# Encoder layer: gMLP, RWKV and mLSTM mixers, then routed top-four experts

A Trainium2 kernel in raw Bass, and a series of changes to it. Each change is traced through the code, then its result is given.

The kernel mixes 256 tokens of width 1024 through three groups of heads, projects them with `w_out`, normalizes, routes each token to four of 32 experts, and normalizes again. The sync engine streams weights into `ring` slots and spare areas of `pool_t`, and the tensor engine multiplies into eight PSUM banks. In the expert loop a 0/1 matrix `sel` gathers up to 64 token rows into `bank[7]`; they are copied to `xsr`, transposed into `xs`, multiplied with `exp_w1` into `bank[4]` and `bank[5]`, gated into `hr`, transposed into `hT`, and multiplied with `exp_w2` into `bank[6]`. A pass covers all 32 experts, and `npass` passes cover experts with more than 64 tokens. In that loop each hand-over between engines is a semaphore whose wait value is computed from the iteration number `it`, or from `turn` for the weight areas that even and odd experts hold apart.

## The kernel

This version passes the check below. Parts that the changes do not touch are left out, as marked.

~~~python
import numpy as np
import concourse.bass as bass
from concourse import mybir
from contextlib import ExitStack
P = 128
D = 1024
S = 256
KD = D // P
NCH = S // P
HD = 64
RH = 6
RW = RH * HD
NP = RH // 2
GW = 256
NE = 32
TOPK = 4
SLOTS = 64
AHEAD = 8
MAXPASS = S // SLOTS
F = 1024
R0 = 512
M0 = R0 + 3 * RW + 256
PIN = M0 + 4 * RW + 24
LEVELS = (2, 4, 8, 16, 32, 64)
KAPPA = float(np.exp(-0.5))
ALPHA = 2.0 ** 0.25
LN_EPS = 1e-5
GN_EPS = 64e-5
BIG = 1e30
C_ID, C_BONE = 0, 128
C_MASK2 = 256
C_GM = C_MASK2 + 512
C_X2 = C_GM + 2 * len(LEVELS) * P
C_HSEL = C_X2 + 2 * P
C_SELM = C_HSEL + 2
C_ONES = C_SELM + RH * P
C_IOTA = C_ONES + P
NCONST = C_IOTA + P
# ... lines 39 to 62 left out
ROWS = {}
# ... lines 64 to 68 left out
NROWS = _n
T_TILES = ([("C", 0, "v", 2), ("C", 128, "wa", 0), ("C", 256, "gd", 0)]
# ... lines 71 to 73 left out
MU_COL = {"r": 0, "k": 3, "v": 6, "wa": 9, "gd": 10}
NR = 11
NT = len(T_TILES)
PIECES = {"C": (R0 + 1024, 384, 2), "A": (R0, 512, 3), "B": (R0 + 512, 512, 4), "D": (M0, 512, 5),
          "E": (M0 + 512, 256, 0), "F": (M0 + 768, 384, 1), "G": (M0 + 1152, 408, 0), "H": (0, 512, 1)}
FILLS = ((0, 2, 0), (0, 3, 1), (1, 2, 0), (1, 3, 1), (0, 0, 2), (0, 1, 0), (1, 0, 2), (1, 1, 0))
OUT_ORDER = ((0, 1), (5, 6), (7, 2), (3, 4))
TOK_TILES = [(p, c) for p in "FGH" for c in range(NCH)]
def encoder_kernel(nc, t, out, dbg=None):
    f32 = mybir.dt.float32
    i32 = mybir.dt.int32
    ALU = mybir.AluOpType
    ACT = mybir.ActivationFunctionType
    X = mybir.AxisListType.X
    ctx = ExitStack()
    with ctx:
        def sem(name):
            return ctx.enter_context(nc.semaphore(name))
        SLOT = 4096
        ring = ctx.enter_context(nc.sbuf_tensor("ring", [P, 6 * SLOT], f32))
        POOLN = 28620
        pool_t = ctx.enter_context(nc.sbuf_tensor("pool", [P, POOLN], f32))
        bank = [ctx.enter_context(nc.psum_tensor(f"bank{i}", [P, 512], f32)) for i in range(8)]
        npass_i = ctx.enter_context(nc.sbuf_tensor("npass_i", [P, 1], i32))
        top = [0]
        def carve(n):
            o = top[0]
            top[0] += n
            assert top[0] <= POOLN, top[0]
            return o
        def view(o, *shape):
            n = int(np.prod(shape))
            a = pool_t[:, o:o + n]
            names = "abcd"[:len(shape)]
            if len(shape) == 1:
                return a
            return a.rearrange(f"p ({' '.join(names)}) -> p {' '.join(names)}",
                               **{k: v for k, v in zip(names[1:], shape[1:])})
        def rview(slot, o, *shape):
            n = int(np.prod(shape))
            a = ring[:, slot * SLOT + o:slot * SLOT + o + n]
            names = "abcd"[:len(shape)]
            if len(shape) == 1:
                return a
            return a.rearrange(f"p ({' '.join(names)}) -> p {' '.join(names)}",
                               **{k: v for k, v in zip(names[1:], shape[1:])})
        def pview(b, o, *shape):
            n = int(np.prod(shape))
            a = bank[b][:, o:o + n]
            names = "abcd"[:len(shape)]
            if len(shape) == 1:
                return a
            return a.rearrange(f"p ({' '.join(names)}) -> p {' '.join(names)}",
                               **{k: v for k, v in zip(names[1:], shape[1:])})
        def spread(a, n):
            return a.unsqueeze(len(a.shape)).broadcast_to(list(a.shape) + [n])
# ... lines 130 to 208 left out
        kds = rview(4, 3584, S)
        ar_ = [rview(5, 1024 * b, 2, NCH, 2, P) for b in range(2)]
        ktz = [rview(5, 2048 + 512 * h, 2, NCH, P) for h in range(2)]
        btz = [rview(5, 3072 + 512 * h, 2, NCH, P) for h in range(2)]
        wout = [rview(h, 0, KD, 512) for h in range(2)]
        ln4 = view(o_s, 4, D)
        top[0] = o_m
        rw = view(carve(KD * NE), KD, NE)
        rb = view(carve(NE), NE)
        lg = view(carve(NCH * NE), NCH, NE)
        mx = view(carve(NCH * 8), NCH, 8)
        mgt = view(carve(NCH * NE), NCH, NE)
        meq = view(carve(NCH * NE), NCH, NE)
        mcum = view(carve(NCH * NE), NCH, NE)
        msk = view(carve(NCH * NE), NCH, NE)
        gates = view(carve(NCH * NE), NCH, NE)
        al_id = view(carve(P), P)
        posm = view(carve(NCH * (NE * MAXPASS + 1)), NCH, NE * MAXPASS + 1)
        gatex = view(carve(NCH * (NE * MAXPASS + 1)), NCH, NE * MAXPASS + 1)
        small = view(carve(32), 32)
        bias = view(carve(F), F)
        hot = view(carve(NE * MAXPASS + 1), NE * MAXPASS + 1)
        sel = view(carve(NCH * SLOTS), NCH, SLOTS)
        esel = view(carve(SLOTS), SLOTS)
        gsel = view(carve(NCH * P), NCH, P)
        xsr = view(carve(512), 512)
        xs = view(carve(512), 4, P)
        gT = view(carve(S), S)
        hr = view(carve(512), 512)
        ur = view(carve(512), 512)
        sg = view(carve(512), 512)
# ... lines 240 to 244 left out
        w1s = [rview(q, 0, 2, 2 * F) for q in range(4)]
        w2s = [rview(4 + h, 0, 4, D) for h in range(2)]
        assert top[0] + SLOT <= POOLN
        w1x = [view(o, 2, 2 * F) for o in (top[0], o_s, o_xT)]
        ident = cst[:, C_ID:C_ID + P]
        bones = cst[:, C_BONE:C_BONE + P]
        ones = cst[:, C_ONES:C_ONES + P]
        hsel = cst[:, C_HSEL:C_HSEL + 2]
        def mask2(d):
            return cst[:, C_MASK2 + 256 * d:C_MASK2 + 256 * d + 256]
        def tri(d, inclusive):
            o = C_MASK2 + 256 * d + P * inclusive
            return cst[:, o:o + P]
        def gmask(d, n):
            o = C_GM + (d * len(LEVELS) + n) * P
            return cst[:, o:o + P]
        def par(name, i):
            return pcol[:, ROWS[name] + i:ROWS[name] + i + 1]
        LNO = {"gg": (0, GW), "gb": (GW, GW), "rg": (2 * GW, RW), "rb": (2 * GW + RW, RW),
               "mg": (2 * GW + 2 * RW, RW)}
# ... lines 265 to 340 left out
        s_moe = sem("routing_ready")
        s_slot = [sem(f"slot{q}_loaded") for q in range(6)]
        s_slotx = [sem(f"odd_slot{q}_loaded") for q in range(3)]
        s_sel = sem("selection_ready")
        s_gath = sem("tokens_gathered")
        s_xs = sem("tokens_evacuated")
        s_gts = sem("gate_selection_transposed")
        s_gtev = sem("gate_selection_evacuated")
        s_w1 = sem("w1_piece_used")
        s_gsum = sem("gate_half_summed")
        s_hg = sem("gate_half_ready")
        s_hs = sem("gate_sigmoid_done")
        s_ht = sem("hidden_ready")
        s_w2 = sem("w2_piece_used")
        s_yev = sem("expert_out_evacuated")
        s_xsr = sem("token_rows_evacuated")
        s_all = sem("all_experts_combined")
        s_out = sem("out_stored")
        s_fin = sem("x2_ready")
# ... lines 360 to 371 left out
        s_msk_c = sem("masks_loaded")
        s_bias = sem("expert_biases_loaded")
        s_late2 = sem("ln2_loaded")
        s_bev = sem("bonus_sums_read")
# ... lines 376 to 378 left out
        s_std2 = sem("row_deviations_ready")
        s_al = sem("scaled_identity_ready")
        s_esel = sem("expert_row_selector_ready")
        s_esu = sem("expert_row_selector_used")
        s_dch = sem("dve_step")
        s_ach = sem("act_step")
        s_pch = sem("pool_step")
        w_in = t["w_in"][0].rearrange("(k p) n -> p k n", p=P)
        w_out = t["w_out"][0].rearrange("(k p) n -> p k n", p=P)
        ew1 = t["exp_w1"][0].rearrange("e (q p j) n -> e q p j n", p=P, j=2)
        ew2 = t["exp_w2"][0].rearrange("e (q p j) n -> e q p j n", p=P, j=4)
        x_d = t["x"][0].rearrange("(c p) d -> p c d", p=P)
        out_d = out[0].rearrange("(c p) d -> p c d", p=P)
        def row_bc(a):
            return a.unsqueeze(0).broadcast_to([P, a.shape[0]])
        block = ctx.enter_context(nc.Block())
        NPAR = 11
        @block.sync
        def _(sp):
            def load_piece(p):
                c0, n, slot = PIECES[p]
                sp.dma_start(rview(slot, 0, KD, n), w_in[:, :, c0:c0 + n]).then_inc(s_piece[p], 16)
# ... lines 401 to 410 left out
            load_piece("G")
            sp.wait_ge(s_proj, NT + 2)
            load_piece("H")
            sp.wait_ge(s_proj, NT + 4)
            sp.dma_start(wout[0], w_out[:, :, 0:512]).then_inc(s_wout, 16)
            sp.wait_ge(s_proj, NT + 6)
            sp.dma_start(wout[1], w_out[:, :, 512:1024]).then_inc(s_wout, 16)
            def load_slot(e, q, odd):
                if q < 4:
                    src = ew1[e][q]
                    if q < 3 and odd:
                        sp.dma_start(w1x[q], src).then_inc(s_slotx[q], 16)
                    else:
                        sp.dma_start(w1s[q], src).then_inc(s_slot[q], 16)
                else:
                    sp.dma_start(w2s[q - 4], ew2[e][q - 4]).then_inc(s_slot[q], 16)
            def first_parts(e, it, odd):
                for q in range(3):
                    sp.wait_ge(s_w1, it * 4 + (q - 7))
                    load_slot(e, q, odd)
            def last_parts(e, it):
                sp.wait_ge(s_w1, it * 4)
                load_slot(e, 3, False)
                for q in range(4, 6):
                    sp.wait_ge(s_w2, it * 2 + (q - 5))
                    load_slot(e, q, False)
            def from_second(it0):
                with sp.Fori(0, AHEAD // 2) as e2:
                    for odd in range(2):
                        e = e2 * 2 + odd
                        first_parts(e + 2, it0 + e + 2, odd)
                        last_parts(e + 1, it0 + e + 1)
                last_parts(AHEAD + 1, it0 + (AHEAD + 1))
                with sp.Fori(AHEAD // 2, NE // 2 - 1) as e2:
                    for odd in range(2):
                        e = e2 * 2 + odd
                        first_parts(e + 2, it0 + e + 2, odd)
                        last_parts(e + 2, it0 + e + 2)
            sp.wait_ge(s_ot, NP)
            for q in (2, 3, 5):
                load_slot(0, q, False)
            sp.wait_ge(s_grp, 7)
            for i, name in enumerate(("ln1_g", "ln1_b")):
                sp.dma_start(ln4[:, i], row_bc(t[name][0])).then_inc(s_late, 16)
            sp.dma_start(rw, t["router_w"][0].rearrange("(k p) e -> p k e", p=P)).then_inc(s_late, 16)
            sp.dma_start(rb, row_bc(t["router_b"][0])).then_inc(s_late, 16)
            for g in range(2):
                sp.dma_start(bias[NE * g:NE * g + NE], t["exp_b1"][0][:, F * g:F * g + F]).then_inc(s_bias, 16)
            sp.dma_start(bias[2 * NE:3 * NE], t["exp_b2"][0]).then_inc(s_bias, 16)
            load_slot(0, 4, False)
            load_slot(1, 0, True)
            sp.wait_ge(s_mix, 4)
            for q in (0, 1):
                load_slot(0, q, False)
            sp.wait_ge(s_x1, NCH)
            load_slot(1, 1, True)
            sp.wait_ge(s_lg, 1)
            load_slot(1, 2, True)
            from_second(0)
            sp.wait_ge(s_moe, 2)
            npass = sp.value_load(npass_i[0:1, 0:1], min_val=1, max_val=MAXPASS)
            with sp.If(npass > 1):
                with sp.Fori(1, npass) as p:
                    first_parts(0, p * NE, False)
                    last_parts(0, p * NE)
                    first_parts(1, p * NE + 1, True)
# ... lines 477 to 485 left out
        def _(act):
            A = nc.scalar.activation
# ... lines 488 to 490 left out
            rows = [("mu0", t["rwkv_mu"][0, 0:1]), ("mu1", t["rwkv_mu"][0, 1:2]), ("w0", t["rwkv_w0"][0]),
                    ("a0", t["rwkv_a0"][0]), ("kk", t["rwkv_k_k"]), ("ka", t["rwkv_k_a"]),
                    ("rk", t["rwkv_r_k"].rearrange("l h d -> l (h d)")), ("cw", t["mlstm_conv_w"][0]),
                    ("cb", t["mlstm_conv_b"]), ("bs", t["gmlp_bs"][0])]
            for name, src in rows:
                n = src.shape[0] * src.shape[1] // P
                act.dma_start(prow[ROWS[name]:ROWS[name] + n, :],
                              src.rearrange("a (n p) -> (a n) p", p=P)).then_inc(s_par, 16)
            act.dma_start(wsraw, t["gmlp_ws"][0].rearrange("h p q -> p h q")).then_inc(s_par, 16)
            act.dma_start(lora2[0:64], t["rwkv_w2"][0].rearrange("d r c -> r d c")).then_inc(s_small, 16)
# ... lines 501 to 520 left out
            def z_sigmoids(pt):
                act.wait_ge(s_z, pt + 1)
                b = 4 + 2 * (pt % 2)
                for d in range(2):
                    A(sigw[:, pt, d], bank[b][:, S * d:S * d + S], ACT.Sigmoid, bias=par("w0", 3 * d + pt))
                    last = A(icl[:, pt, d], bank[b + 1][:, S * d:S * d + S], ACT.Sigmoid,
                             bias=par("a0", 3 * d + pt))
                last.then_inc(s_sig, 1)
# ... lines 529 to 564 left out
            def inv_root(which):
                roots[0] += 1
                act.wait_ge(s_var, roots[0])
                v = stat[which][1]
                A(v, v, ACT.Ln).then_inc(s_ach, 1)
                achain[0] += 1
                act.wait_ge(s_ach, achain[0])
                A(v, v, ACT.Exp, scale=-0.5).then_inc(s_std, 1)
            def key_scales(pt):
                if pt:
                    act.wait_ge(s_bon, pt)
                A(rrk, rT[:, pt], ACT.Copy, scale=par("rk", pt))
                A(kka, kT[:, pt], ACT.Copy, scale=par("ka", pt)).then_inc(s_ksc, 1)
            def decay_exps(pt):
                act.wait_ge(s_rel, pt + 1)
                A(e_inv, srel, ACT.Exp, scale=KAPPA)
                A(e_inc, srel, ACT.Exp, scale=-KAPPA)
                A(gam[:, pt % 2], gam[:, pt % 2], ACT.Exp, scale=-KAPPA)
                A(s_exc, s_exc, ACT.Exp, scale=-KAPPA).then_inc(s_exp, 1)
# ... lines 584 to 591 left out
            act.wait_ge(s_ach, 1)
            A(row1[0:6], row1[0:6], ACT.Ln, bias=1.0).then_inc(s_gact, 1)
            def factors(h):
                act.wait_ge(s_arg, h + 1)
                A(ebuf, ebuf, ACT.Exp, scale=-1.0).then_inc(s_de, 1)
# ... lines 597 to 653 left out
            def wide_root(n):
                act.wait_ge(s_var2, n)
                v = mvar[:, (n - 1) % 2, 1:2]
                achain[0] += 1
                A(v, v, ACT.Ln).then_inc(s_ach, 1)
                act.wait_ge(s_ach, achain[0])
                A(v, v, ACT.Exp, scale=-0.5).then_inc(s_std2, 1)
# ... lines 661 to 669 left out
            act.wait_ge(s_gath, 1)
            A(xsr, bank[7][:, :], ACT.Copy).then_inc(s_xsr, 1)
            act.wait_ge(s_gtr2, 1)
            A(xs, pview(7, 0, 4, P), ACT.Copy).then_inc(s_xs, 1)
            act.wait_ge(s_moe, 2)
            npass = act.value_load(npass_i[0:1, 0:1], min_val=1, max_val=MAXPASS)
            with act.Fori(0, npass) as p:
                with act.Fori(0, NE) as e:
                    it = p * NE + e
                    act.wait_ge(s_gts, it + 1)
                    A(gT, bank[6][:, 0:S], ACT.Copy).then_inc(s_gtev, 1)
                    act.wait_ge(s_hg, it + 1)
                    A(sg, hr, ACT.Sigmoid, scale=1.702).then_inc(s_hs, 1)
                    act.wait_ge(s_gath, it + 2)
                    A(xsr, bank[7][:, :], ACT.Copy).then_inc(s_xsr, 1)
                    act.wait_ge(s_htr, it + 1)
                    A(hT, pview(4, 0, 4, P), ACT.Copy).then_inc(s_htev, 1)
                    act.wait_ge(s_gtr2, it + 2)
                    A(xs, pview(7, 0, 4, P), ACT.Copy).then_inc(s_xs, 1)
                    act.wait_ge(s_w2, it * 2 + 2)
                    A(ysb, bank[6][:, :], ACT.Copy).then_inc(s_yev, 1)
# ... lines 691 to 693 left out
        def _(pe):
# ... lines 695 to 711 left out
            def piece_ready(p):
                if p not in loaded:
                    pe.wait_ge(s_piece[p], 16)
                    loaded.append(p)
            def bank_free(i):
                if i >= 4:
                    if i - 4 < NT:
                        pe.wait_ge(s_shift, i - 3)
                    else:
                        pe.wait_ge(s_base, i - 3)
            def t_tile(i):
                p, col, _, _ = T_TILES[i]
                piece_ready(p)
                bank_free(i)
                w = rview(PIECES[p][2], 0, KD, PIECES[p][1])
                for k in range(KD):
                    last = mm(bank[i % 4][:, 0:S], w[:, k, col:col + P], xT[:, k], start=(k == 0), stop=(k == KD - 1))
                last.then_inc(s_proj, 1)
# ... lines 730 to 787 left out
            def m_rows(h):
                if h:
                    pe.wait_ge(s_pt, h)
                for d in range(2):
                    last = mm(bank[3][:, S * d:S * d + S], cst[0:RH, C_SELM + P * h:C_SELM + P * h + P],
                              row1[0:RH, d], start=True, stop=True)
                last.then_inc(s_mb, 1)
            def scores(h):
                pe.wait_ge(s_arg, h + 1)
                hp = slice(HD * (h % 2), HD * (h % 2) + HD)
                for sc in range(NCH):
                    last = mm(bank[3][:, S * sc:S * sc + S], qk[hp, 3 + h // 2, P * sc:P * sc + P], qk[hp, h // 2],
                              start=True, stop=True)
                last.then_inc(s_sc, 1)
# ... lines 802 to 813 left out
            def gate_cols():
                pe.wait_ge(s_grow, 2)
                for kind, r in ((0, row3), (1, row0)):
                    for d in range(2):
                        for c in range(NCH):
                            i = 12 * (2 * kind + d) + RH * c
                            tr(bank[7][:, i:i + RH], r[0:RH, d, P * c:P * c + P], ident[0:RH, 0:RH])
            def scans_turned(pt):
                pe.wait_ge(s_oTe, pt + 1)
                pe.wait_ge(s_hn, 2 * pt + 2)
                for c in range(NCH):
                    last = tr(bank[7][:, P * c:P * c + P], oT[:, c], ident)
                last.then_inc(s_ot, 1)
            def bonus_sums(pt):
                if pt:
                    pe.wait_ge(s_oev, pt)
                pe.wait_ge(s_bon, pt + 1)
                for c in range(NCH):
                    last = mm(bank[7][:, 64 + 2 * c:66 + 2 * c], bon[:, pt, P * c:P * c + P], hsel, start=True, stop=True)
                last.then_inc(s_bs, 1)
# ... lines 834 to 839 left out
            for pt in range(NP):
# ... lines 841 to 900 left out
                def v_of(c, h):
                    return vtok[:, c, HD * (2 * pt + h):HD * (2 * pt + h) + HD]
# ... lines 903 to 934 left out
                for c in range(NCH):
                    for d in range(2):
# ... lines 937 to 940 left out
                        for h in range(2):
                            j = 2 * h + c
                            mm(bank[3][HD * h:HD * h + HD, P * c:P * c + P], v_of(c, h), nqT[:, d, j, P:2 * P],
                               start=False, stop=False)
                    last = mm(bank[3][:, P * c:P * c + P], hst[:, 1 - c], ar[:, 1 - c, c, 1], start=False, stop=True)
                last.then_inc(s_o, 1)
            pe.wait_ge(s_wout, 32)
            for g, (ka, kb) in enumerate(OUT_ORDER):
                pe.wait_ge(s_grp, 7 if g == 3 else 6)
                for n, k in enumerate((ka, kb)):
                    for c in range(NCH):
                        last = tr(pview(g, 0, 2, S)[:, n, P * c:P * c + P], grp[:, c, P * k:P * k + P], ident)
                last.then_inc(s_gT, 1)
                if g == 2:
                    scans_turned(NP - 1)
                    pe.wait_ge(s_gTe, 3)
                    for c in range(NCH):
                        if c == 1:
                            pe.wait_ge(s_oev, NP)
                        for hf in range(2):
                            for k in range(6):
                                mm(bank[4 + 2 * c + hf][:, :], xT[:, k, P * c:P * c + P],
                                   wout[hf][:, OUT_ORDER[k // 2][k % 2]], start=(k == 0), stop=False)
            pe.wait_ge(s_gTe, 4)
            for c in range(NCH):
                for hf in range(2):
                    for k in (6, 7):
                        last = mm(bank[4 + 2 * c + hf][:, :], xT[:, k, P * c:P * c + P],
                                  wout[hf][:, OUT_ORDER[k // 2][k % 2]], start=False, stop=(k == 7))
                    last.then_inc(s_mix, 1)
            pe.wait_ge(s_late, 16 * 4)
            for c in range(NCH):
                pe.wait_ge(s_x1, c + 1)
                for q in range(2):
                    for k in range(4):
                        last = tr(pview(2 * c + q, 0, 4, P)[:, k], x_tok[:, c, P * (4 * q + k):P * (4 * q + k + 1)], ident)
                    last.then_inc(s_x1t, 1)
                for k in range(KD):
# ... lines 979 to 983 left out
            for c in range(NCH):
                for hf in range(2):
                    mm(bank[2 * c + hf][:, :], al_id, x_tok[:, c, 512 * hf:512 * hf + 512], start=True, stop=False,
                       skip_group_check=True)
            pe.wait_ge(s_msk, 1)
            mm(bank[5][:, 0:NE], tri(0, 0), msk[:, 0], start=True, stop=True)
            mm(bank[5][:, NE:2 * NE], ones, msk[:, 0], start=True, stop=False)
            mm(bank[5][:, NE:2 * NE], tri(0, 0), msk[:, 1], start=False, stop=True)
            mm(bank[5][:, 2 * NE:3 * NE], ones, msk[:, 0], start=True, stop=False)
            mm(bank[5][:, 2 * NE:3 * NE], ones, msk[:, 1], start=False, stop=True).then_inc(s_pos, 1)
            def gather_rows():
                for c in range(NCH):
                    for hf in range(2):
                        last = mm(bank[7][SLOTS * hf:SLOTS * hf + SLOTS, :], sel[:, c], x_tok[:, c, 512 * hf:512 * hf + 512],
                                  start=(c == 0), stop=(c == NCH - 1))
                last.then_inc(s_gath, 1)
            def gather_turn(n):
                pe.wait_ge(s_xsr, n)
                for j in range(4):
                    o = 256 * (j // 2) + j % 2
                    last = tr(pview(7, 0, 4, P)[:, j], xsr[:, o:o + 255:2], ident)
                last.then_inc(s_gtr2, 1)
            def combine(c, stop):
                for hf in range(2):
                    hp = slice(SLOTS * hf, SLOTS * hf + SLOTS)
                    last = mm(bank[2 * c + hf][:, :], gT[hp, P * c:P * c + P], ysb[hp, :], start=False, stop=stop,
                              skip_group_check=True)
                return last
            def bias_rows(n):
                for g in range(n):
                    gp = slice(NE * g, NE * g + NE)
                    for hf in range(2):
                        last = mm(bank[4 + g][SLOTS * hf:SLOTS * hf + SLOTS, :], esel[gp],
                                  bias[gp, 512 * hf:512 * hf + 512], start=True, stop=False)
                return last
            def expert(it, turn, odd):
                pe.wait_ge(s_xs, it + 1)
                for q in range(4):
                    if q < 3:
                        pe.wait_ge((s_slotx if odd else s_slot)[q], turn * 16 + 16)
                    else:
                        pe.wait_ge(s_slot[q], it * 16 + 16)
                    w = w1x[q] if odd and q < 3 else w1s[q]
                    for g in range(2):
                        for k in (2 * q, 2 * q + 1):
                            lhs = xs[:, k % 4, SLOTS * (k // 4):SLOTS * (k // 4) + SLOTS]
                            for hf in range(2):
                                hp = slice(SLOTS * hf, SLOTS * hf + SLOTS)
                                o = F * g + 512 * hf
                                last = mm(bank[4 + g][hp, :], lhs, w[:, k % 2, o:o + 512], start=False,
                                          stop=(k == KD - 1))
                        if q == 3 and g == 0:
                            last.then_inc(s_gsum, 1)
                    last.then_inc(s_w1, 1)
                    if q == 0:
                        pe.wait_ge(s_yev, it + 1)
                        for c in range(NCH):
                            combine(c, False)
                    if q == 1:
                        pe.wait_ge(s_gsel, it + 1)
                        for c in range(NCH):
                            last = tr(bank[6][:, P * c:P * c + P], gsel[:, c], ident)
                        last.then_inc(s_gts, 1)
                pe.wait_ge(s_sel, it + 2)
                gather_rows()
                pe.wait_ge(s_ht, it + 1)
                for j in range(4):
                    last = tr(pview(4, 0, 4, P)[:, j], hr[:, j:j + 509:4], ident)
                last.then_inc(s_htr, 1)
                gather_turn(it + 2)
                pe.wait_ge(s_esel, it + 2)
                pe.wait_ge(s_gtev, it + 1)
                pe.wait_ge(s_htev, it + 1)
                bias_rows(3).then_inc(s_esu, 1)
                for k in range(KD):
                    if k % 4 == 0:
                        pe.wait_ge(s_slot[4 + k // 4], it * 16 + 16)
                    for hf in range(2):
                        last = mm(bank[6][SLOTS * hf:SLOTS * hf + SLOTS, :],
                                  hT[:, k % 4, SLOTS * (k // 4):SLOTS * (k // 4) + SLOTS],
                                  w2s[k // 4][:, k % 4, 512 * hf:512 * hf + 512], start=False, stop=(k == KD - 1))
                    if k % 4 == 3:
                        last.then_inc(s_w2, 1)
            pe.wait_ge(s_sel, 1)
            gather_rows()
            gather_turn(1)
            pe.wait_ge(s_bias, 48)
            pe.wait_ge(s_zero, 1)
            pe.wait_ge(s_moe, 2)
            pe.wait_ge(s_esel, 1)
            bias_rows(2).then_inc(s_esu, 1)
            npass = pe.value_load(npass_i[0:1, 0:1], min_val=1, max_val=MAXPASS)
            with pe.Fori(0, npass) as p:
                with pe.Fori(0, NE // 2) as e2:
                    for odd in range(2):
                        expert(p * NE + e2 * 2 + odd, p * (NE // 2) + e2, odd)
            pe.wait_ge(s_yev, npass * NE + 1)
            for c in range(NCH):
                combine(c, True).then_inc(s_all, 1)
        @block.gpsimd
        def _(pool):
            nc.gpsimd.memset(hst, 0.0)
            nc.gpsimd.memset(mv[:, :, :, HD:HD + 1], 1.0).then_inc(s_one, 1)
            pool.wait_ge(s_piece["B"], 16)
            for k, src in (("gg", "gmlp_ln_g"), ("gb", "gmlp_ln_b"), ("rg", "rwkv_ln_g"), ("rb", "rwkv_ln_b"),
                           ("mg", "mlstm_ln_g")):
                o, n = LNO[k]
                pool.dma_start(lnb[:, o:o + n], row_bc(t[src][0])).then_inc(s_lnb, 16)
            def mask_factors(h):
                pool.wait_ge(s_de, h + 1)
                for d in range(2):
                    diag = ebuf[:, d].rearrange("p (b t) -> p b t", b=3)[:, 0::2]
                    last = nc.gpsimd.tensor_tensor(diag, diag, tri(d, 1).unsqueeze(1).broadcast_to([P, 2, P]), ALU.mult)
                last.then_inc(s_dm, 1)
            for pt in range(NP):
                for d in range(2):
                    pool.wait_ge(s_prev, 8 * pt + 2 + 2 * d)
                    m = mpT[:, d, :, 0:P]
                    nc.gpsimd.tensor_tensor(m, m, ident.unsqueeze(1).broadcast_to([P, 4, P]), ALU.add).then_inc(s_pch, 1)
                    pool.wait_ge(s_pch, 2 * pt + d + 1)
                    x2 = cst[:, C_X2 + P * d:C_X2 + P * d + P]
# ... lines 1105 to 1111 left out
        def _(dve):
            steps = [0]
            norms = [0]
            V = nc.vector
            def link(ins):
                steps[0] += 1
                ins.then_inc(s_dch, 1)
                dve.wait_ge(s_dch, steps[0])
            def norm_a(which, a, tmp, w, eps):
                g = a.shape[1]
                mean, var = stat[which][0][:, 0:g], stat[which][1][:, 0:g]
                link(V.tensor_reduce(mean, a, X, ALU.add))
                link(V.tensor_scalar(mean, mean, 1.0 / w, None, ALU.mult))
                link(V.tensor_tensor(a, a, spread(mean, w), ALU.subtract))
                link(V.tensor_tensor(tmp, a, a, ALU.mult))
                link(V.tensor_reduce(var, tmp, X, ALU.add))
                V.tensor_scalar(var, var, 1.0 / w, eps, ALU.mult, ALU.add).then_inc(s_var, 1)
            def norm_b(which, a, w):
                norms[0] += 1
                dve.wait_ge(s_std, norms[0])
                g = a.shape[1]
                link(V.tensor_tensor(a, a, spread(stat[which][1][:, 0:g], w), ALU.mult))
            def flat(a):
                return a.rearrange("p c h e -> p (c h) e")
            def rows(key, pt):
                o = LNO[key][0] + P * pt
                return wide(lnb[:, o:o + P], 2)
            def wide(a, n):
                return a.unsqueeze(1).broadcast_to([P, n] + list(a.shape[1:]))
# ... lines 1141 to 1146 left out
            link(V.scalar_tensor_tensor(own, m0, -1.0, m1, ALU.mult, ALU.subtract))
            V.tensor_scalar(own, own, 1.0, None, ALU.add).then_inc(s_pev, 1)
            def shifted(i):
                dve.wait_ge(s_base, i + 1)
# ... lines 1151 to 1172 left out
            kkf = kk.rearrange("p a s -> p (a s)")
            V.tensor_scalar(kkf[:, 0:512], bank[6][:, :], 1e-24, None, ALU.max).then_inc(s_kmx, 1)
            V.tensor_scalar(kkf[:, 512:768], bank[7][:, 0:S], 1e-24, None, ALU.max).then_inc(s_kmx, 1)
            for i in range(13, NT):
                shifted(i)
# ... lines 1178 to 1199 left out
            def prep_keys(pt):
                dve.wait_ge(s_ksc, pt + 1)
                link(V.scalar_tensor_tensor(tmpk, icl[:, pt], -1.0, wide(kka, 2), ALU.add, ALU.mult))
                link(V.tensor_tensor(kdir, tmpk, wide(kT[:, pt], 2), ALU.add))
                link(V.tensor_tensor(kds, kdir[:, 0], kdir[:, 1], ALU.add))
                V.tensor_tensor(bon[:, pt], rrk, kds, ALU.mult).then_inc(s_bon, 1)
                link(V.tensor_tensor(tmpk, icl[:, pt], wide(kk[:, pt], 2), ALU.mult))
# ... lines 1207 to 1211 left out
                def by_chunk(a):
                    return a.rearrange("p d (c t) -> p d c t", c=NCH)
# ... lines 1214 to 1258 left out
            def gmlp_out():
                dve.wait_ge(s_gmix, 1)
                for g in range(4):
                    last = V.scalar_tensor_tensor(grp[:, :, HD * g:HD * g + HD], pview(3, P * g, NCH, HD), par("bs", g),
                                                  gel[:, :, HD * g:HD * g + HD], ALU.add, ALU.mult)
                last.then_inc(s_grp, 1)
            def args(h):
                dve.wait_ge(s_mb, h + 1)
                if h:
                    dve.wait_ge(s_pt, h)
                for d, col, sc, t0, n in ((0, 0, 0, 0, S), (0, S, 1, P, P), (1, 0, 0, 0, P), (1, P, 1, 0, S)):
                    last = V.tensor_scalar(ebuf[:, d, col:col + n], bank[3][:, S * d + t0:S * d + t0 + n],
                                           gcolm[:, d, sc, h:h + 1], 0.0, ALU.subtract, ALU.max)
                last.then_inc(s_arg, 1)
# ... lines 1273 to 1294 left out
            def scans_out(pt):
                dve.wait_ge(s_ot, pt + 1)
                V.tensor_copy(orw, pview(7, 0, NCH, 2, HD)).then_inc(s_oev, 1)
                dve.wait_ge(s_oev, pt + 1)
            def mlstm_norm_b(pt):
                norm_b("m", flat(hm), HD)
                h2 = hm.rearrange("p c h e -> p c (h e)")
                link(V.tensor_tensor(h2, h2, rows("mg", pt), ALU.mult))
                V.tensor_tensor(grp[:, :, GW + RW + P * pt:GW + RW + P * pt + P], h2, osig[:, :, P * pt:P * pt + P],
                                ALU.mult).then_inc(s_grp, 1)
# ... lines 1305 to 1375 left out
            rwkv_norm_b(NP - 1)
            def layer_norm(c, which, src):
                a = [x_tok[:, c, 512 * hf:512 * hf + 512] for hf in range(2)]
                for hf in range(2):
                    last = V.bn_stats(bns[:, c, hf], src[hf])
                link(last)
                link(V.bn_aggr(mvar[:, c], bns[:, c].rearrange("p a b -> p (a b)")))
                V.tensor_scalar(mvar[:, c, 1:2], mvar[:, c, 1:2], LN_EPS, None, ALU.add).then_inc(s_var2, 1)
                for hf in range(2):
                    last = V.scalar_tensor_tensor(a[hf], src[hf], mvar[:, c, 0:1],
                                                  ln4[:, 2 * which, 512 * hf:512 * hf + 512], ALU.subtract, ALU.mult)
                link(last)
                dve.wait_ge(s_std2, 2 * which + c + 1)
                return V.scalar_tensor_tensor(x_tok[:, c], x_tok[:, c], mvar[:, c, 1:2], ln4[:, 2 * which + 1],
                                              ALU.mult, ALU.add)
            dve.wait_ge(s_late, 16 * 4)
            for c in range(NCH):
                dve.wait_ge(s_mix, 2 * c + 2)
                for hf in range(2):
                    xh = x_tok[:, c, 512 * hf:512 * hf + 512]
                    last = V.scalar_tensor_tensor(xh, xh, ALPHA, bank[4 + 2 * c + hf][:, :], ALU.mult, ALU.add)
                link(last)
                layer_norm(c, 0, [x_tok[:, c, 0:512], x_tok[:, c, 512:1024]]).then_inc(s_x1, 1)
            iota = cst[:, C_IOTA:C_IOTA + P]
            V.tensor_scalar(al_id, ident, ALPHA, None, ALU.mult).then_inc(s_al, 1)
            link(V.memset(hot[0:3 * NE], 0.0))
            for i in range(MAXPASS):
                for g in range(3):
                    gp = slice(NE * g, NE * g + NE)
                    o = NE * i + (g == 2)
                    last = V.tensor_copy(hot[gp, o:o + NE], ident[gp, gp])
            link(last)
            V.tensor_scalar(esel[0:3 * NE], ones[0:3 * NE, 0:SLOTS], hot[0:3 * NE, 0:1], None, ALU.mult).then_inc(s_esel, 1)
            dve.wait_ge(s_lg, 1)
            link(V.tensor_tensor(lg, pview(4, 0, NCH, NE), wide(rb, NCH), ALU.add))
            for c in range(NCH):
                last = V.max(mx[:, c], lg[:, c])
            link(last)
            v4 = mx[:, :, TOPK - 1:TOPK].broadcast_to([P, NCH, NE])
            V.tensor_scalar(small[:, 0:2], mx[:, :, 0], -1.0, None, ALU.mult).then_inc(s_rexp_in, 1)
            V.tensor_tensor(mgt, lg, v4, ALU.is_gt)
            link(V.tensor_tensor(meq, lg, v4, ALU.is_equal))
            V.tensor_reduce(small[:, 4:6], mgt, X, ALU.add)
            for c in range(NCH):
                last = V.tensor_tensor_scan(mcum[:, c], ones[:, 0:NE], meq[:, c], 0.0, ALU.mult, ALU.add)
            link(last)
            link(V.tensor_scalar(small[:, 4:6], small[:, 4:6], -1.0, float(TOPK), ALU.mult, ALU.add))
# ... lines 1423 to 1432 left out
            link(V.scalar_tensor_tensor(mcum, pview(5, 0, NCH, NE), 1.0, msk, ALU.add, ALU.mult))
            for i in range(MAXPASS):
                last = V.tensor_scalar(posm[:, :, NE * i:NE * i + NE], mcum, -1.0 - SLOTS * i, None, ALU.add)
                if i == 0:
                    link(last)
                    for c in range(NCH):
                        last = V.tensor_scalar(sel[:, c], iota[:, 0:SLOTS], posm[:, c, 0:1], None, ALU.is_equal)
                    last.then_inc(s_sel, 1)
            for i in range(MAXPASS):
                V.tensor_copy(gatex[:, :, NE * i:NE * i + NE], gates)
            V.memset(posm[:, :, NE * MAXPASS:], -1.0)
            link(V.memset(gatex[:, :, NE * MAXPASS:], 0.0))
            V.tensor_reduce(small[:, 12:13], bank[5][:, 2 * NE:3 * NE], X, ALU.max).then_inc(s_moe, 1)
            dve.wait_ge(s_moe, 1)
            link(V.tensor_scalar(small[:, 16:17], small[:, 12:13], float(SLOTS), None, ALU.is_gt))
            for i in range(2, MAXPASS):
                link(V.scalar_tensor_tensor(small[:, 16:17], small[:, 12:13], float(SLOTS * i), small[:, 16:17],
                                            ALU.is_gt, ALU.add))
            V.tensor_scalar(npass_i[:, :], small[:, 16:17], 1.0, None, ALU.add).then_inc(s_moe, 1)
            dve.wait_ge(s_moe, 2)
            npass = dve.value_load(npass_i[0:1, 0:1], min_val=1, max_val=MAXPASS)
            with dve.Fori(0, npass) as p:
                with dve.Fori(0, NE) as e:
                    it = p * NE + e
                    dve.wait_ge(s_w1, it * 4 + 1)
                    for c in range(NCH):
                        last = V.tensor_scalar(gsel[:, c], iota, posm[:, c, bass.ds(it, 1)],
                                               gatex[:, c, bass.ds(it, 1)], ALU.is_equal, ALU.mult)
                    last.then_inc(s_gsel, 1)
                    for c in range(NCH):
                        last = V.tensor_scalar(sel[:, c], iota[:, 0:SLOTS], posm[:, c, bass.ds(it + 1, 1)], None,
                                               ALU.is_equal)
                    last.then_inc(s_sel, 1)
                    dve.wait_ge(s_esu, it + 1)
                    V.tensor_scalar(esel[0:3 * NE], ones[0:3 * NE, 0:SLOTS], hot[0:3 * NE, bass.ds(it + 1, 1)], None,
                                    ALU.mult).then_inc(s_esel, 1)
                    dve.wait_ge(s_gsum, it + 1)
                    V.tensor_scalar(hr, bank[4][:, :], 7.0, None, ALU.min).then_inc(s_hg, 1)
                    dve.wait_ge(s_w1, it * 4 + 4)
                    V.tensor_scalar(ur, bank[5][:, :], 7.0, -7.0, ALU.min, ALU.max).then_inc(s_hu, 1)
                    dve.wait_ge(s_hs, it + 1)
                    V.tensor_tensor(hr, hr, sg, ALU.mult).then_inc(s_hm, 1)
                    dve.wait_ge(s_hu, it + 1)
                    dve.wait_ge(s_hm, it + 1)
                    V.scalar_tensor_tensor(hr, ur, 1.0, hr, ALU.add, ALU.mult).then_inc(s_ht, 1)
            dve.wait_ge(s_late2, 32)
            for c in range(NCH):
                dve.wait_ge(s_all, c + 1)
                layer_norm(c, 1, [bank[2 * c + hf][:, :] for hf in range(2)]).then_inc(s_fin, 1)
_INS = ["x", "w_in", "gmlp_ln_g", "gmlp_ln_b", "gmlp_ws", "gmlp_bs", "rwkv_mu", "rwkv_w0", "rwkv_w2", "rwkv_a0",
        "rwkv_a2", "rwkv_g2", "rwkv_k_k", "rwkv_k_a", "rwkv_r_k", "rwkv_ln_g", "rwkv_ln_b", "mlstm_conv_w",
        "mlstm_conv_b", "mlstm_gate_b", "mlstm_ln_g", "w_out", "ln1_g", "ln1_b", "router_w", "router_b",
        "exp_w1", "exp_b1", "exp_w2", "exp_b2", "ln2_g", "ln2_b"]
DEBUG = False
def kernel(**inputs):
    import concourse.bacc as bacc
    from concourse.bass_utils import run_bass_kernel_spmd
    nc = bacc.Bacc("TRN2", target_bir_lowering=False, num_devices=1)
    f32 = mybir.dt.float32
    arrays, t = {}, {}
    for name in _INS:
        a = np.ascontiguousarray(inputs[name])
        arrays[f"in_{name}"] = a
        t[name] = nc.dram_tensor(f"in_{name}", a.shape, mybir.dt.from_np(a.dtype), kind="ExternalInput").ap()
    arrays["in_consts"] = constants()
    t["consts"] = nc.dram_tensor("in_consts", (P, NCONST), f32, kind="ExternalInput").ap()
    out = nc.dram_tensor("out", (1, S, D), f32, kind="ExternalOutput").ap()
    dbg = {"grp": nc.dram_tensor("dbg_grp", (S, D), f32, kind="ExternalOutput").ap()} if DEBUG else None
    encoder_kernel(nc, t, out, dbg)
    r = run_bass_kernel_spmd(nc, [arrays], core_ids=[0])
    return r.results[0]["out"]
~~~

## The check

Each version is built for the chip and then run in the instruction-level simulator with its race detector on. The run must end, and the outputs must be finite and agree with the reference within bounds. A version can fail by a data race (a PSUM bank conflict among them), a semaphore race, a deadlock, NaN or inf, wrong values, a read of memory that it has not written, or a refusal by the build. The simulator fills memory that was never written with NaN and refuses most reads of bytes that still belong to an earlier tile.

## Change 1, to the kernel above

~~~diff
--- before.py
+++ after.py
@@ -1000,8 +1000,7 @@
             def gather_turn(n):
                 pe.wait_ge(s_xsr, n)
                 for j in range(4):
-                    o = 256 * (j // 2) + j % 2
-                    last = tr(pview(7, 0, 4, P)[:, j], xsr[:, o:o + 255:2], ident)
+                    last = tr(pview(7, 0, 4, P)[:, j], xsr[:, P * j:P * j + P], ident)
                 last.then_inc(s_gtr2, 1)
             def combine(c, stop):
                 for hf in range(2):
~~~

The change makes `gather_turn` transpose four contiguous 128-column blocks of `xsr` in place of four stride-2 column sets. Two things are to be checked: whether each partition of `xs` block `k` holds the feature whose `exp_w1` row sits on that partition of `w1s` or `w1x`, and whether the four slices together read every column of `xsr` once, after `s_xsr` covers its write.

`ew1` is viewed as `"e (q p j) n -> e q p j n"` with `j=2`, so partition p, index j of `w1s[q]` or `w1x[q]` holds row 256q + 2p + j of `exp_w1`. `gather_rows` puts feature 512·hf + o into column o of partitions 64·hf to 64·hf + 63, and that is copied to `xsr`. With `xsr[:, P * j:P * j + P]`, partition p of block j receives column 128j + p.

`expert` multiplies block `k % 4`, half `k // 4` of `xs` by `w[:, k % 2, o:o + 512]`. The left side carries feature 128k + p; the weight carries row 256(k // 2) + 2p + k % 2. At k = 0, partition 5 pairs feature 5 with row 10. The indices agree only at p = 0 for even k and p = 127 for odd k.

The slices start at 0, 128, 256 and 384, so all 512 columns are read once, and `pe.wait_ge(s_xsr, n)` covers the n-th copy. The data is complete but multiplied by the wrong rows, so `bank[4]` and `bank[5]` are wrong for every expert.

Verdict: it gives wrong values.

Result: the version gave wrong values.

~~~text
output 0 (1, 256, 1024): relative error 3.301e-01 (under 2e-2 is asked for); farthest at (0, 222, 771): -1.49813973903656 for 0.36408016085624695
~~~

## Change 2, to the kernel above

~~~diff
--- before.py
+++ after.py
@@ -347,7 +347,6 @@
         s_gts = sem("gate_selection_transposed")
         s_gtev = sem("gate_selection_evacuated")
         s_w1 = sem("w1_piece_used")
-        s_gsum = sem("gate_half_summed")
         s_hg = sem("gate_half_ready")
         s_hs = sem("gate_sigmoid_done")
         s_ht = sem("hidden_ready")
@@ -385,8 +384,8 @@
         s_pch = sem("pool_step")
         w_in = t["w_in"][0].rearrange("(k p) n -> p k n", p=P)
         w_out = t["w_out"][0].rearrange("(k p) n -> p k n", p=P)
-        ew1 = t["exp_w1"][0].rearrange("e (q p j) n -> e q p j n", p=P, j=2)
-        ew2 = t["exp_w2"][0].rearrange("e (q p j) n -> e q p j n", p=P, j=4)
+        ew1 = t["exp_w1"][0].rearrange("e (k p) n -> e p k n", p=P)
+        ew2 = t["exp_w2"][0].rearrange("e (k p) n -> e p k n", p=P)
         x_d = t["x"][0].rearrange("(c p) d -> p c d", p=P)
         out_d = out[0].rearrange("(c p) d -> p c d", p=P)
         def row_bc(a):
@@ -417,13 +416,13 @@
             sp.dma_start(wout[1], w_out[:, :, 512:1024]).then_inc(s_wout, 16)
             def load_slot(e, q, odd):
                 if q < 4:
-                    src = ew1[e][q]
+                    src = ew1[e][:, 2 * q:2 * q + 2]
                     if q < 3 and odd:
                         sp.dma_start(w1x[q], src).then_inc(s_slotx[q], 16)
                     else:
                         sp.dma_start(w1s[q], src).then_inc(s_slot[q], 16)
                 else:
-                    sp.dma_start(w2s[q - 4], ew2[e][q - 4]).then_inc(s_slot[q], 16)
+                    sp.dma_start(w2s[q - 4], ew2[e][:, 4 * (q - 4):4 * (q - 4) + 4]).then_inc(s_slot[q], 16)
             def first_parts(e, it, odd):
                 for q in range(3):
                     sp.wait_ge(s_w1, it * 4 + (q - 7))
@@ -1000,8 +999,7 @@
             def gather_turn(n):
                 pe.wait_ge(s_xsr, n)
                 for j in range(4):
-                    o = 256 * (j // 2) + j % 2
-                    last = tr(pview(7, 0, 4, P)[:, j], xsr[:, o:o + 255:2], ident)
+                    last = tr(pview(7, 0, 4, P)[:, j], xsr[:, P * j:P * j + P], ident)
                 last.then_inc(s_gtr2, 1)
             def combine(c, stop):
                 for hf in range(2):
@@ -1024,16 +1022,14 @@
                     else:
                         pe.wait_ge(s_slot[q], it * 16 + 16)
                     w = w1x[q] if odd and q < 3 else w1s[q]
-                    for g in range(2):
-                        for k in (2 * q, 2 * q + 1):
-                            lhs = xs[:, k % 4, SLOTS * (k // 4):SLOTS * (k // 4) + SLOTS]
+                    for k in (2 * q, 2 * q + 1):
+                        lhs = xs[:, k % 4, SLOTS * (k // 4):SLOTS * (k // 4) + SLOTS]
+                        for g in range(2):
                             for hf in range(2):
                                 hp = slice(SLOTS * hf, SLOTS * hf + SLOTS)
                                 o = F * g + 512 * hf
                                 last = mm(bank[4 + g][hp, :], lhs, w[:, k % 2, o:o + 512], start=False,
                                           stop=(k == KD - 1))
-                        if q == 3 and g == 0:
-                            last.then_inc(s_gsum, 1)
                     last.then_inc(s_w1, 1)
                     if q == 0:
                         pe.wait_ge(s_yev, it + 1)
@@ -1048,7 +1044,7 @@
                 gather_rows()
                 pe.wait_ge(s_ht, it + 1)
                 for j in range(4):
-                    last = tr(pview(4, 0, 4, P)[:, j], hr[:, j:j + 509:4], ident)
+                    last = tr(pview(4, 0, 4, P)[:, j], hr[:, P * j:P * j + P], ident)
                 last.then_inc(s_htr, 1)
                 gather_turn(it + 2)
                 pe.wait_ge(s_esel, it + 2)
@@ -1463,18 +1459,17 @@
                         last = V.tensor_scalar(sel[:, c], iota[:, 0:SLOTS], posm[:, c, bass.ds(it + 1, 1)], None,
                                                ALU.is_equal)
                     last.then_inc(s_sel, 1)
-                    dve.wait_ge(s_esu, it + 1)
-                    V.tensor_scalar(esel[0:3 * NE], ones[0:3 * NE, 0:SLOTS], hot[0:3 * NE, bass.ds(it + 1, 1)], None,
-                                    ALU.mult).then_inc(s_esel, 1)
-                    dve.wait_ge(s_gsum, it + 1)
+                    dve.wait_ge(s_w1, it * 4 + 4)
                     V.tensor_scalar(hr, bank[4][:, :], 7.0, None, ALU.min).then_inc(s_hg, 1)
-                    dve.wait_ge(s_w1, it * 4 + 4)
                     V.tensor_scalar(ur, bank[5][:, :], 7.0, -7.0, ALU.min, ALU.max).then_inc(s_hu, 1)
                     dve.wait_ge(s_hs, it + 1)
                     V.tensor_tensor(hr, hr, sg, ALU.mult).then_inc(s_hm, 1)
                     dve.wait_ge(s_hu, it + 1)
                     dve.wait_ge(s_hm, it + 1)
                     V.scalar_tensor_tensor(hr, ur, 1.0, hr, ALU.add, ALU.mult).then_inc(s_ht, 1)
+                    dve.wait_ge(s_esu, it + 1)
+                    V.tensor_scalar(esel[0:NE], ones[0:NE, 0:SLOTS], hot[0:NE, bass.ds(it + 1, 1)], None,
+                                    ALU.mult).then_inc(s_esel, 1)
             dve.wait_ge(s_late2, 32)
             for c in range(NCH):
                 dve.wait_ge(s_all, c + 1)
~~~

The change loads expert weights in 128-row blocks, transposes contiguous columns, drops `s_gsum`, and refreshes `esel` later on `NE` partitions. Two things are to be checked: whether the row order of `ew1` and `ew2` matches the column blocks taken from `xsr` and `hr`, and whether every partition of `esel` that `bias_rows(3)` reads selects the expert whose bias that bank needs.

The view `"e (k p) n -> e p k n"`, sliced `2 * q:2 * q + 2`, puts row 128k + p of `exp_w1` on partition p. Contiguous blocks of `xsr` give feature 512(k // 4) + 128(k % 4) + p, which is 128k + p. `w2s[k // 4][:, k % 4]` holds row 128k + p, and the contiguous blocks of `hr` give the same hidden index. The row order holds.

`bias_rows(3)` reads `esel` on partitions 0-31, 32-63 and 64-95 for banks 4, 5 and 6. In `hot`, column c below 128 selects expert c % 32 in the first two groups; `o = NE * i + (g == 2)` shifts the third by one, so its column 0 is all zeros. The write before the loop fills all 96 partitions from column 0.

The loop now writes only `esel[0:NE]`. Partitions 32-63 stay on expert 0 and 64-95 stay zero. From expert 1 on, `bank[5]` starts from expert 0's up bias, and `bank[6]` never receives `exp_b2`. `s_esel` and `s_esu` still advance once per trip, so nothing stalls and the outputs are wrong.

Verdict: it gives wrong values.

Result: the version gave wrong values.

~~~text
output 0 (1, 256, 1024): relative error 6.866e-02 (under 2e-2 is asked for); farthest at (0, 16, 262): 1.3299368619918823 for 1.7648932933807373
~~~

## Change 3, to the kernel above

~~~diff
--- before.py
+++ after.py
@@ -347,7 +347,6 @@
         s_gts = sem("gate_selection_transposed")
         s_gtev = sem("gate_selection_evacuated")
         s_w1 = sem("w1_piece_used")
-        s_gsum = sem("gate_half_summed")
         s_hg = sem("gate_half_ready")
         s_hs = sem("gate_sigmoid_done")
         s_ht = sem("hidden_ready")
@@ -385,8 +384,8 @@
         s_pch = sem("pool_step")
         w_in = t["w_in"][0].rearrange("(k p) n -> p k n", p=P)
         w_out = t["w_out"][0].rearrange("(k p) n -> p k n", p=P)
-        ew1 = t["exp_w1"][0].rearrange("e (q p j) n -> e q p j n", p=P, j=2)
-        ew2 = t["exp_w2"][0].rearrange("e (q p j) n -> e q p j n", p=P, j=4)
+        ew1 = t["exp_w1"][0].rearrange("e (k p) n -> e p k n", p=P)
+        ew2 = t["exp_w2"][0].rearrange("e (k p) n -> e p k n", p=P)
         x_d = t["x"][0].rearrange("(c p) d -> p c d", p=P)
         out_d = out[0].rearrange("(c p) d -> p c d", p=P)
         def row_bc(a):
@@ -417,13 +416,13 @@
             sp.dma_start(wout[1], w_out[:, :, 512:1024]).then_inc(s_wout, 16)
             def load_slot(e, q, odd):
                 if q < 4:
-                    src = ew1[e][q]
+                    src = ew1[e][:, 2 * q:2 * q + 2]
                     if q < 3 and odd:
                         sp.dma_start(w1x[q], src).then_inc(s_slotx[q], 16)
                     else:
                         sp.dma_start(w1s[q], src).then_inc(s_slot[q], 16)
                 else:
-                    sp.dma_start(w2s[q - 4], ew2[e][q - 4]).then_inc(s_slot[q], 16)
+                    sp.dma_start(w2s[q - 4], ew2[e][:, 4 * (q - 4):4 * (q - 4) + 4]).then_inc(s_slot[q], 16)
             def first_parts(e, it, odd):
                 for q in range(3):
                     sp.wait_ge(s_w1, it * 4 + (q - 7))
@@ -1000,8 +999,7 @@
             def gather_turn(n):
                 pe.wait_ge(s_xsr, n)
                 for j in range(4):
-                    o = 256 * (j // 2) + j % 2
-                    last = tr(pview(7, 0, 4, P)[:, j], xsr[:, o:o + 255:2], ident)
+                    last = tr(pview(7, 0, 4, P)[:, j], xsr[:, P * j:P * j + P], ident)
                 last.then_inc(s_gtr2, 1)
             def combine(c, stop):
                 for hf in range(2):
@@ -1024,16 +1022,14 @@
                     else:
                         pe.wait_ge(s_slot[q], it * 16 + 16)
                     w = w1x[q] if odd and q < 3 else w1s[q]
-                    for g in range(2):
-                        for k in (2 * q, 2 * q + 1):
-                            lhs = xs[:, k % 4, SLOTS * (k // 4):SLOTS * (k // 4) + SLOTS]
+                    for k in (2 * q, 2 * q + 1):
+                        lhs = xs[:, k % 4, SLOTS * (k // 4):SLOTS * (k // 4) + SLOTS]
+                        for g in range(2):
                             for hf in range(2):
                                 hp = slice(SLOTS * hf, SLOTS * hf + SLOTS)
                                 o = F * g + 512 * hf
                                 last = mm(bank[4 + g][hp, :], lhs, w[:, k % 2, o:o + 512], start=False,
                                           stop=(k == KD - 1))
-                        if q == 3 and g == 0:
-                            last.then_inc(s_gsum, 1)
                     last.then_inc(s_w1, 1)
                     if q == 0:
                         pe.wait_ge(s_yev, it + 1)
@@ -1048,7 +1044,7 @@
                 gather_rows()
                 pe.wait_ge(s_ht, it + 1)
                 for j in range(4):
-                    last = tr(pview(4, 0, 4, P)[:, j], hr[:, j:j + 509:4], ident)
+                    last = tr(pview(4, 0, 4, P)[:, j], hr[:, P * j:P * j + P], ident)
                 last.then_inc(s_htr, 1)
                 gather_turn(it + 2)
                 pe.wait_ge(s_esel, it + 2)
@@ -1466,9 +1462,8 @@
                     dve.wait_ge(s_esu, it + 1)
                     V.tensor_scalar(esel[0:3 * NE], ones[0:3 * NE, 0:SLOTS], hot[0:3 * NE, bass.ds(it + 1, 1)], None,
                                     ALU.mult).then_inc(s_esel, 1)
-                    dve.wait_ge(s_gsum, it + 1)
+                    dve.wait_ge(s_w1, it * 4 + 4)
                     V.tensor_scalar(hr, bank[4][:, :], 7.0, None, ALU.min).then_inc(s_hg, 1)
-                    dve.wait_ge(s_w1, it * 4 + 4)
                     V.tensor_scalar(ur, bank[5][:, :], 7.0, -7.0, ALU.min, ALU.max).then_inc(s_hu, 1)
                     dve.wait_ge(s_hs, it + 1)
                     V.tensor_tensor(hr, hr, sg, ALU.mult).then_inc(s_hm, 1)
~~~

The change loads expert weights in 128-row blocks, transposes contiguous columns of `xsr` and `hr`, interleaves the gate and up matmuls, and drops `s_gsum`. Two things are to be checked: whether `s_w1` at `it * 4 + 4` implies that the sums in `bank[4]` are complete, and whether `xs` and `hT` hold on each partition the index of the weight row there.

In `expert`, `last.then_inc(s_w1, 1)` stands after each q, so the fourth increment of iteration `it` sits on the matmul with k = 7, g = 1, hf = 1, which writes `bank[5]`. The k = 7 matmuls into `bank[4]` are issued just before it. The Trainium skill's page "TensorE: Matmul & The Clock Gate" says matmuls start and complete in program order, so `dve.wait_ge(s_w1, it * 4 + 4)` also covers `bank[4]`. The tensor engine next writes that bank after `pe.wait_ge(s_ht, it + 1)`, which follows the vector engine's reads of both banks.

`load_slot` puts row 128(2q + j) + p of `exp_w1` on partition p, which is 128k + p for k = 2q + j. The contiguous slice of `xsr` puts feature 512(k // 4) + 128(k % 4) + p there, the same number. For the second product, `w2s[k // 4][:, k % 4]` holds row 128k + p, and `hr[:, P * j:P * j + P]` gives `hT` hidden index 512(k // 4) + 128(k % 4) + p. Both products pair equal indices on all 128 partitions.

Verdict: it passes the check.

Result: the version passed the check.

## Change 4, on top of change 3

This one passes the check and is taken as given; later changes start from it.

~~~diff
--- before.py
+++ after.py
@@ -215,6 +215,7 @@
         top[0] = o_m
         rw = view(carve(KD * NE), KD, NE)
         rb = view(carve(NE), NE)
+        b2 = view(carve(D), D)
         lg = view(carve(NCH * NE), NCH, NE)
         mx = view(carve(NCH * 8), NCH, 8)
         mgt = view(carve(NCH * NE), NCH, NE)
@@ -226,7 +227,7 @@
         posm = view(carve(NCH * (NE * MAXPASS + 1)), NCH, NE * MAXPASS + 1)
         gatex = view(carve(NCH * (NE * MAXPASS + 1)), NCH, NE * MAXPASS + 1)
         small = view(carve(32), 32)
-        bias = view(carve(F), F)
+        b1 = view(carve(2 * F), 2 * F)
         hot = view(carve(NE * MAXPASS + 1), NE * MAXPASS + 1)
         sel = view(carve(NCH * SLOTS), NCH, SLOTS)
         esel = view(carve(SLOTS), SLOTS)
@@ -453,9 +454,8 @@
                 sp.dma_start(ln4[:, i], row_bc(t[name][0])).then_inc(s_late, 16)
             sp.dma_start(rw, t["router_w"][0].rearrange("(k p) e -> p k e", p=P)).then_inc(s_late, 16)
             sp.dma_start(rb, row_bc(t["router_b"][0])).then_inc(s_late, 16)
-            for g in range(2):
-                sp.dma_start(bias[NE * g:NE * g + NE], t["exp_b1"][0][:, F * g:F * g + F]).then_inc(s_bias, 16)
-            sp.dma_start(bias[2 * NE:3 * NE], t["exp_b2"][0]).then_inc(s_bias, 16)
+            sp.dma_start(b2[0:NE], t["exp_b2"][0]).then_inc(s_bias, 16)
+            sp.dma_start(b1[0:NE], t["exp_b1"][0]).then_inc(s_bias, 16)
             load_slot(0, 4, False)
             load_slot(1, 0, True)
             sp.wait_ge(s_mix, 4)
@@ -1007,14 +1007,13 @@
                     last = mm(bank[2 * c + hf][:, :], gT[hp, P * c:P * c + P], ysb[hp, :], start=False, stop=stop,
                               skip_group_check=True)
                 return last
-            def bias_rows(n):
-                for g in range(n):
-                    gp = slice(NE * g, NE * g + NE)
+            def expert(it, turn, odd):
+                pe.wait_ge(s_esel, it + 1)
+                for g in range(2):
                     for hf in range(2):
-                        last = mm(bank[4 + g][SLOTS * hf:SLOTS * hf + SLOTS, :], esel[gp],
-                                  bias[gp, 512 * hf:512 * hf + 512], start=True, stop=False)
-                return last
-            def expert(it, turn, odd):
+                        hp = slice(SLOTS * hf, SLOTS * hf + SLOTS)
+                        mm(bank[4 + g][hp, :], esel[0:NE], b1[0:NE, F * g + 512 * hf:F * g + 512 * hf + 512],
+                           start=True, stop=False)
                 pe.wait_ge(s_xs, it + 1)
                 for q in range(4):
                     if q < 3:
@@ -1042,15 +1041,17 @@
                         last.then_inc(s_gts, 1)
                 pe.wait_ge(s_sel, it + 2)
                 gather_rows()
+                pe.wait_ge(s_gtev, it + 1)
+                for hf in range(2):
+                    last = mm(bank[6][SLOTS * hf:SLOTS * hf + SLOTS, :], esel[0:NE], b2[0:NE, 512 * hf:512 * hf + 512],
+                              start=True, stop=False)
+                last.then_inc(s_esu, 1)
                 pe.wait_ge(s_ht, it + 1)
                 for j in range(4):
                     last = tr(pview(4, 0, 4, P)[:, j], hr[:, P * j:P * j + P], ident)
                 last.then_inc(s_htr, 1)
                 gather_turn(it + 2)
-                pe.wait_ge(s_esel, it + 2)
-                pe.wait_ge(s_gtev, it + 1)
                 pe.wait_ge(s_htev, it + 1)
-                bias_rows(3).then_inc(s_esu, 1)
                 for k in range(KD):
                     if k % 4 == 0:
                         pe.wait_ge(s_slot[4 + k // 4], it * 16 + 16)
@@ -1063,11 +1064,9 @@
             pe.wait_ge(s_sel, 1)
             gather_rows()
             gather_turn(1)
-            pe.wait_ge(s_bias, 48)
+            pe.wait_ge(s_bias, 32)
             pe.wait_ge(s_zero, 1)
             pe.wait_ge(s_moe, 2)
-            pe.wait_ge(s_esel, 1)
-            bias_rows(2).then_inc(s_esu, 1)
             npass = pe.value_load(npass_i[0:1, 0:1], min_val=1, max_val=MAXPASS)
             with pe.Fori(0, npass) as p:
                 with pe.Fori(0, NE // 2) as e2:
@@ -1459,9 +1458,6 @@
                         last = V.tensor_scalar(sel[:, c], iota[:, 0:SLOTS], posm[:, c, bass.ds(it + 1, 1)], None,
                                                ALU.is_equal)
                     last.then_inc(s_sel, 1)
-                    dve.wait_ge(s_esu, it + 1)
-                    V.tensor_scalar(esel[0:3 * NE], ones[0:3 * NE, 0:SLOTS], hot[0:3 * NE, bass.ds(it + 1, 1)], None,
-                                    ALU.mult).then_inc(s_esel, 1)
                     dve.wait_ge(s_w1, it * 4 + 4)
                     V.tensor_scalar(hr, bank[4][:, :], 7.0, None, ALU.min).then_inc(s_hg, 1)
                     V.tensor_scalar(ur, bank[5][:, :], 7.0, -7.0, ALU.min, ALU.max).then_inc(s_hu, 1)
@@ -1470,6 +1466,9 @@
                     dve.wait_ge(s_hu, it + 1)
                     dve.wait_ge(s_hm, it + 1)
                     V.scalar_tensor_tensor(hr, ur, 1.0, hr, ALU.add, ALU.mult).then_inc(s_ht, 1)
+                    dve.wait_ge(s_esu, it + 1)
+                    V.tensor_scalar(esel[0:NE], ones[0:NE, 0:SLOTS], hot[0:NE, bass.ds(it + 1, 1)], None,
+                                    ALU.mult).then_inc(s_esel, 1)
             dve.wait_ge(s_late2, 32)
             for c in range(NCH):
                 dve.wait_ge(s_all, c + 1)
~~~

## Change 5, on top of change 4

~~~diff
--- before.py
+++ after.py
@@ -385,8 +385,8 @@
         s_pch = sem("pool_step")
         w_in = t["w_in"][0].rearrange("(k p) n -> p k n", p=P)
         w_out = t["w_out"][0].rearrange("(k p) n -> p k n", p=P)
-        ew1 = t["exp_w1"][0].rearrange("e (k p) n -> e p k n", p=P)
-        ew2 = t["exp_w2"][0].rearrange("e (k p) n -> e p k n", p=P)
+        ew1 = t["exp_w1"][0].rearrange("e (q p j) n -> e q p j n", p=P, j=2)
+        ew2 = t["exp_w2"][0].rearrange("e (q p j) n -> e q p j n", p=P, j=4)
         x_d = t["x"][0].rearrange("(c p) d -> p c d", p=P)
         out_d = out[0].rearrange("(c p) d -> p c d", p=P)
         def row_bc(a):
@@ -417,13 +417,13 @@
             sp.dma_start(wout[1], w_out[:, :, 512:1024]).then_inc(s_wout, 16)
             def load_slot(e, q, odd):
                 if q < 4:
-                    src = ew1[e][:, 2 * q:2 * q + 2]
+                    src = ew1[e][q]
                     if q < 3 and odd:
                         sp.dma_start(w1x[q], src).then_inc(s_slotx[q], 16)
                     else:
                         sp.dma_start(w1s[q], src).then_inc(s_slot[q], 16)
                 else:
-                    sp.dma_start(w2s[q - 4], ew2[e][:, 4 * (q - 4):4 * (q - 4) + 4]).then_inc(s_slot[q], 16)
+                    sp.dma_start(w2s[q - 4], ew2[e][q - 4]).then_inc(s_slot[q], 16)
             def first_parts(e, it, odd):
                 for q in range(3):
                     sp.wait_ge(s_w1, it * 4 + (q - 7))
@@ -999,7 +999,8 @@
             def gather_turn(n):
                 pe.wait_ge(s_xsr, n)
                 for j in range(4):
-                    last = tr(pview(7, 0, 4, P)[:, j], xsr[:, P * j:P * j + P], ident)
+                    o = 256 * (j // 2) + j % 2
+                    last = tr(pview(7, 0, 4, P)[:, j], xsr[:, o:o + 255:2], ident)
                 last.then_inc(s_gtr2, 1)
             def combine(c, stop):
                 for hf in range(2):
@@ -1393,14 +1394,10 @@
                 layer_norm(c, 0, [x_tok[:, c, 0:512], x_tok[:, c, 512:1024]]).then_inc(s_x1, 1)
             iota = cst[:, C_IOTA:C_IOTA + P]
             V.tensor_scalar(al_id, ident, ALPHA, None, ALU.mult).then_inc(s_al, 1)
-            link(V.memset(hot[0:3 * NE], 0.0))
             for i in range(MAXPASS):
-                for g in range(3):
-                    gp = slice(NE * g, NE * g + NE)
-                    o = NE * i + (g == 2)
-                    last = V.tensor_copy(hot[gp, o:o + NE], ident[gp, gp])
-            link(last)
-            V.tensor_scalar(esel[0:3 * NE], ones[0:3 * NE, 0:SLOTS], hot[0:3 * NE, 0:1], None, ALU.mult).then_inc(s_esel, 1)
+                V.tensor_copy(hot[0:NE, NE * i:NE * i + NE], ident[0:NE, 0:NE])
+            link(V.memset(hot[0:NE, NE * MAXPASS:], 0.0))
+            V.tensor_scalar(esel[0:NE], ones[0:NE, 0:SLOTS], hot[0:NE, 0:1], None, ALU.mult).then_inc(s_esel, 1)
             dve.wait_ge(s_lg, 1)
             link(V.tensor_tensor(lg, pview(4, 0, NCH, NE), wide(rb, NCH), ALU.add))
             for c in range(NCH):
~~~

The change loads `ew1` and `ew2` with adjacent rows sharing a partition, makes `gather_turn` read stride-2 columns, and builds `hot` on `NE` partitions. Two things are to be checked: whether every column of `hot` that `esel` is built from is written with the right expert row, and whether the `hr` columns transposed into `hT` match the rows of `ew2` on each partition.

`hot` has `NE * MAXPASS + 1` = 129 columns. The four `V.tensor_copy` calls put the 32 by 32 identity into columns 0 to 127, so column c selects expert c % 32, and `hot[0:NE, NE * MAXPASS:]` zeroes column 128. The loop reads column it + 1, which runs from 1 to at most 128, and `esel` is read only on partitions 0 to 31. Column 128 is read only in the last trip of a fourth pass, and that `esel` feeds no matmul. `hot` holds.

For `ew1`, partition p carries row 256(k // 2) + 2p + k % 2, and the stride-2 slices of `xsr` give that same feature. For `ew2`, `"e (q p j) n -> e q p j n"` with `j=4` puts row 512(k // 4) + 4p + k % 4 there. The line `tr(pview(4, 0, 4, P)[:, j], hr[:, P * j:P * j + P], ident)` is unchanged, so `hT` holds hidden index 512(k // 4) + 128(k % 4) + p.

At k = 0, partition 1 multiplies hidden value 1 by row 4. Equality needs 127(k % 4) = 3p, met only at p = 0 and p = 127, so `bank[6]` is wrong for every expert.

Verdict: it gives wrong values.

Result: the version gave wrong values.

~~~text
output 0 (1, 256, 1024): relative error 3.326e-01 (under 2e-2 is asked for); farthest at (0, 34, 192): 2.292740821838379 for 0.34300732612609863
~~~

## Change 6, on top of change 4

~~~diff
--- before.py
+++ after.py
@@ -385,8 +385,8 @@
         s_pch = sem("pool_step")
         w_in = t["w_in"][0].rearrange("(k p) n -> p k n", p=P)
         w_out = t["w_out"][0].rearrange("(k p) n -> p k n", p=P)
-        ew1 = t["exp_w1"][0].rearrange("e (k p) n -> e p k n", p=P)
-        ew2 = t["exp_w2"][0].rearrange("e (k p) n -> e p k n", p=P)
+        ew1 = t["exp_w1"][0].rearrange("e (q p j) n -> e q p j n", p=P, j=2)
+        ew2 = t["exp_w2"][0].rearrange("e (q p j) n -> e q p j n", p=P, j=4)
         x_d = t["x"][0].rearrange("(c p) d -> p c d", p=P)
         out_d = out[0].rearrange("(c p) d -> p c d", p=P)
         def row_bc(a):
@@ -417,13 +417,13 @@
             sp.dma_start(wout[1], w_out[:, :, 512:1024]).then_inc(s_wout, 16)
             def load_slot(e, q, odd):
                 if q < 4:
-                    src = ew1[e][:, 2 * q:2 * q + 2]
+                    src = ew1[e][q]
                     if q < 3 and odd:
                         sp.dma_start(w1x[q], src).then_inc(s_slotx[q], 16)
                     else:
                         sp.dma_start(w1s[q], src).then_inc(s_slot[q], 16)
                 else:
-                    sp.dma_start(w2s[q - 4], ew2[e][:, 4 * (q - 4):4 * (q - 4) + 4]).then_inc(s_slot[q], 16)
+                    sp.dma_start(w2s[q - 4], ew2[e][q - 4]).then_inc(s_slot[q], 16)
             def first_parts(e, it, odd):
                 for q in range(3):
                     sp.wait_ge(s_w1, it * 4 + (q - 7))
@@ -1393,14 +1393,10 @@
                 layer_norm(c, 0, [x_tok[:, c, 0:512], x_tok[:, c, 512:1024]]).then_inc(s_x1, 1)
             iota = cst[:, C_IOTA:C_IOTA + P]
             V.tensor_scalar(al_id, ident, ALPHA, None, ALU.mult).then_inc(s_al, 1)
-            link(V.memset(hot[0:3 * NE], 0.0))
             for i in range(MAXPASS):
-                for g in range(3):
-                    gp = slice(NE * g, NE * g + NE)
-                    o = NE * i + (g == 2)
-                    last = V.tensor_copy(hot[gp, o:o + NE], ident[gp, gp])
-            link(last)
-            V.tensor_scalar(esel[0:3 * NE], ones[0:3 * NE, 0:SLOTS], hot[0:3 * NE, 0:1], None, ALU.mult).then_inc(s_esel, 1)
+                V.tensor_copy(hot[0:NE, NE * i:NE * i + NE], ident[0:NE, 0:NE])
+            link(V.memset(hot[0:NE, NE * MAXPASS:], 0.0))
+            V.tensor_scalar(esel[0:NE], ones[0:NE, 0:SLOTS], hot[0:NE, 0:1], None, ALU.mult).then_inc(s_esel, 1)
             dve.wait_ge(s_lg, 1)
             link(V.tensor_tensor(lg, pview(4, 0, NCH, NE), wide(rb, NCH), ALU.add))
             for c in range(NCH):
~~~

The change loads `ew1` and `ew2` with adjacent rows sharing a partition and builds `hot` on its first `NE` partitions only. Two things are to be checked: whether the columns that `gather_turn` and `expert` transpose from `xsr` and `hr` match the weight rows on each partition, and whether every element of `hot` that a later `esel` reads has been written.

With `"e (q p j) n -> e q p j n"`, partition p of the `exp_w1` slots holds row 256(k // 2) + 2p + k % 2, and partition p of `w2s` holds row 512(k // 4) + 4p + k % 4. Neither transpose line is in the diff: `xsr[:, P * j:P * j + P]` and `hr[:, P * j:P * j + P]` both place index 128k + p on partition p.

The first product meets the mismatch first. At k = 0, partition 3 multiplies feature 3 by row 6, so `bank[4]` and `bank[5]` are wrong before `hr` exists. The second product adds its own fault: at k = 0, partition 3 multiplies hidden value 3 by row 12.

`hot` has 129 columns. Four copies of the identity fill columns 0 to 127 on partitions 0 to 31, and the `memset` fills column 128. `esel` reads column 0 and then it + 1, which is at most 128, on those 32 partitions, so every element read is written. The fault is confined to the row order, and every expert's contribution to the output is wrong.

Verdict: it gives wrong values.

Result: the version gave wrong values.

~~~text
output 0 (1, 256, 1024): relative error 3.326e-01 (under 2e-2 is asked for); farthest at (0, 79, 192): 3.099076271057129 for 1.1120612621307373
~~~
